# A hand-synchronised two-layer trunk in raw Bass: pooling, attention and gated merge, then PEER top-k search with a 16-slot row-gather ring sharing one SBUF arena

A Trainium2 kernel in raw Bass, reviewed for correctness before it was run.

## The reference

~~~python
import jax, jax.numpy as jnp
from jax import lax
import numpy as np
D_MODEL = 1024
BATCH = 1
SEQ = 256
DEPTH = 2
POOL_WINDOWS = (2, 4, 8, 16)
N_POOL_GROUPS = len(POOL_WINDOWS)
POOL_WIDTH = D_MODEL // 2
POOL_GROUP = POOL_WIDTH // N_POOL_GROUPS
POOL_OUT_GROUP = D_MODEL // N_POOL_GROUPS
ATTN_HEADS = 8
HEAD_DIM = 64
ATTN_WIDTH = ATTN_HEADS * HEAD_DIM
MOBA_BLOCK = 256
MOBA_TOPK = 3
Q_CHUNK = 16
N_BRANCHES = 2
IN_WIDTH = POOL_WIDTH + 3 * ATTN_WIDTH + N_BRANCHES * D_MODEL
PEER_HEADS = 8
PEER_NKEYS = 128
PEER_EXPERTS = PEER_NKEYS * PEER_NKEYS
PEER_QDIM = 256
PEER_HALF = PEER_QDIM // 2
PEER_TOPK = 16
TOKEN_CHUNK = 128
EPS = 1e-6
kernel_name = "hybrid_pool_moba_peer_trunk"
def rmsnorm(x, g):
    xf = x.astype(jnp.float32)
    y = xf * lax.rsqrt(jnp.mean(xf * xf, axis=-1, keepdims=True) + EPS)
    return (y * g.astype(jnp.float32)).astype(x.dtype)
def alibi_slopes(n_heads):
    return jnp.asarray([2.0 ** (-8.0 * (h + 1) / n_heads) for h in range(n_heads)], jnp.float32)
def pool_mixer(p, w_pool, pool_scale):
    B_, S_, _ = p.shape
    pf = p.astype(jnp.float32)
    c = jnp.pad(jnp.cumsum(pf, axis=1), ((0, 0), (1, 0), (0, 0)))
    pos = jnp.arange(S_)
    outs = []
    for gi, w in enumerate(POOL_WINDOWS):
        cg = c[..., gi * POOL_GROUP:(gi + 1) * POOL_GROUP]
        start = jnp.maximum(pos + 1 - w, 0)
        cnt = (pos + 1 - start).astype(jnp.float32)
        win_mean = (cg[:, 1:] - jnp.take(cg, start, axis=1)) / cnt[None, :, None]
        outs.append(win_mean - pf[..., gi * POOL_GROUP:(gi + 1) * POOL_GROUP])
    m = jnp.stack(outs, axis=2)
    y = jnp.einsum('bsgc,gco->bsgo', m, w_pool.astype(jnp.float32)).reshape(B_, S_, D_MODEL)
    return (y * pool_scale.astype(jnp.float32)).astype(p.dtype)
def moba_attention(q, k, v):
    B_, H_, S_, dh = q.shape
    n_blk = -(-S_ // MOBA_BLOCK)
    pad = n_blk * MOBA_BLOCK - S_
    kp = jnp.pad(k, ((0, 0), (0, 0), (0, pad), (0, 0)))
    vp = jnp.pad(v, ((0, 0), (0, 0), (0, pad), (0, 0)))
    k_blocks = kp.reshape(B_, H_, n_blk, MOBA_BLOCK, dh)
    v_blocks = vp.reshape(B_, H_, n_blk, MOBA_BLOCK, dh)
    k_mean = jnp.mean(k_blocks.astype(jnp.float32), axis=3)
    top = min(MOBA_TOPK, n_blk)
    slopes = alibi_slopes(H_)
    scale = dh ** -0.5
    b_ix = jnp.arange(B_)[:, None, None, None]
    h_ix = jnp.arange(H_)[None, :, None, None]
    blk_ids = jnp.arange(n_blk)
    offs = jnp.arange(MOBA_BLOCK)
    def chunk(ci):
        t0 = ci * Q_CHUNK
        qc = lax.dynamic_slice_in_dim(q, t0, Q_CHUNK, axis=2).astype(jnp.float32)
        t = t0 + jnp.arange(Q_CHUNK)
        own = t0 // MOBA_BLOCK
        bscore = jnp.einsum('bhcd,bhnd->bhcn', qc, k_mean)
        bscore = jnp.where(blk_ids < own, bscore, -jnp.inf)
        _, sel = lax.top_k(bscore, top)
        sel_ok = sel < own
        kg = k_blocks[b_ix, h_ix, sel].astype(jnp.float32)
        vg = v_blocks[b_ix, h_ix, sel].astype(jnp.float32)
        s_sel = jnp.einsum('bhcd,bhcjkd->bhcjk', qc, kg) * scale
        dist_sel = t[None, None, :, None, None] - (sel[..., None] * MOBA_BLOCK + offs)
        s_sel = s_sel - slopes[None, :, None, None, None] * dist_sel
        s_sel = jnp.where(sel_ok[..., None], s_sel, -jnp.inf)
        k_own = lax.dynamic_slice_in_dim(kp, own * MOBA_BLOCK, MOBA_BLOCK, axis=2).astype(jnp.float32)
        v_own = lax.dynamic_slice_in_dim(vp, own * MOBA_BLOCK, MOBA_BLOCK, axis=2).astype(jnp.float32)
        dist_own = t[:, None] - (own * MOBA_BLOCK + offs)[None, :]
        s_own = jnp.einsum('bhcd,bhkd->bhck', qc, k_own) * scale
        s_own = s_own - slopes[None, :, None, None] * dist_own
        s_own = jnp.where(dist_own >= 0, s_own, -jnp.inf)
        s_all = jnp.concatenate([s_sel.reshape(B_, H_, Q_CHUNK, top * MOBA_BLOCK), s_own], axis=-1)
        pr = jax.nn.softmax(s_all, axis=-1)
        p_sel = pr[..., :top * MOBA_BLOCK].reshape(B_, H_, Q_CHUNK, top, MOBA_BLOCK)
        p_own = pr[..., top * MOBA_BLOCK:]
        o = (jnp.einsum('bhcjk,bhcjkd->bhcd', p_sel, vg)
             + jnp.einsum('bhck,bhkd->bhcd', p_own, v_own))
        return o.astype(q.dtype)
    out = lax.map(chunk, jnp.arange(S_ // Q_CHUNK))
    return out.transpose(1, 2, 0, 3, 4).reshape(B_, H_, S_, dh)
def peer_ffn(x, w_q, sub_keys, u, v):
    B_, S_, D_ = x.shape
    xt = x.reshape((B_ * S_) // TOKEN_CHUNK, TOKEN_CHUNK, D_)
    def chunk(xc):
        q = (xc @ w_q).reshape(TOKEN_CHUNK, PEER_HEADS, 2, PEER_HALF).astype(jnp.float32)
        s = jnp.einsum('thpd,pkd->thpk', q, sub_keys.astype(jnp.float32))
        sv, si = lax.top_k(s, PEER_TOPK)
        cand = sv[:, :, 0, :, None] + sv[:, :, 1, None, :]
        cand_id = si[:, :, 0, :, None] * PEER_NKEYS + si[:, :, 1, None, :]
        cv, ci = lax.top_k(cand.reshape(TOKEN_CHUNK, PEER_HEADS, PEER_TOPK * PEER_TOPK), PEER_TOPK)
        eid = jnp.take_along_axis(cand_id.reshape(TOKEN_CHUNK, PEER_HEADS, PEER_TOPK * PEER_TOPK), ci, axis=-1)
        g = jax.nn.softmax(cv, axis=-1)
        ug = u[eid].astype(jnp.float32)
        vg = v[eid].astype(jnp.float32)
        act = jax.nn.gelu(jnp.einsum('thkd,td->thk', ug, xc.astype(jnp.float32)))
        y = jnp.einsum('thk,thkd->td', g * act, vg)
        return y.astype(x.dtype)
    return lax.map(chunk, xt).reshape(B_, S_, D_)
def hybrid_layer(x, g_mix, w_in, w_pool, pool_scale, w_attn_up, w_out, g_ffn, w_peer_q, peer_keys, peer_u, peer_v):
    B_, S_, _ = x.shape
    h = rmsnorm(x, g_mix)
    z = h @ w_in
    o1 = POOL_WIDTH
    o2 = o1 + ATTN_WIDTH
    o3 = o2 + ATTN_WIDTH
    o4 = o3 + ATTN_WIDTH
    p, q, k, v, gl = z[..., :o1], z[..., o1:o2], z[..., o2:o3], z[..., o3:o4], z[..., o4:]
    branch_a = pool_mixer(p, w_pool, pool_scale)
    to_heads = lambda t: t.reshape(B_, S_, ATTN_HEADS, HEAD_DIM).transpose(0, 2, 1, 3)
    o = moba_attention(to_heads(q), to_heads(k), to_heads(v))
    branch_b = o.transpose(0, 2, 1, 3).reshape(B_, S_, ATTN_WIDTH) @ w_attn_up
    gates = jax.nn.sigmoid(gl.astype(jnp.float32)).astype(x.dtype)
    merged = gates[..., :D_MODEL] * branch_a + gates[..., D_MODEL:] * branch_b
    x = x + merged @ w_out
    x = x + peer_ffn(rmsnorm(x, g_ffn), w_peer_q, peer_keys, peer_u, peer_v)
    return x
def setup_inputs(seed: int = 0) -> dict:
    key = jax.random.key(seed)
    ks = jax.random.split(key, 14)
    f = jnp.float32
    nrm = lambda k_, shape, s: jax.random.normal(k_, shape, f) * s
    return {
        "x": nrm(ks[0], (BATCH, SEQ, D_MODEL), 1.0),
        "mix_norm": 1.0 + nrm(ks[1], (DEPTH, D_MODEL), 0.02),
        "w_in": nrm(ks[2], (DEPTH, D_MODEL, IN_WIDTH), D_MODEL ** -0.5),
        "w_pool": nrm(ks[3], (DEPTH, N_POOL_GROUPS, POOL_GROUP, POOL_OUT_GROUP), POOL_GROUP ** -0.5),
        "pool_scale": 1.0 + nrm(ks[4], (DEPTH, D_MODEL), 0.02),
        "w_attn_up": nrm(ks[5], (DEPTH, ATTN_WIDTH, D_MODEL), ATTN_WIDTH ** -0.5),
        "w_out": nrm(ks[6], (DEPTH, D_MODEL, D_MODEL), D_MODEL ** -0.5),
        "ffn_norm": 1.0 + nrm(ks[7], (DEPTH, D_MODEL), 0.02),
        "peer_wq": nrm(ks[8], (DEPTH, D_MODEL, PEER_HEADS * PEER_QDIM), D_MODEL ** -0.5),
        "peer_keys": nrm(ks[9], (DEPTH, 2, PEER_NKEYS, PEER_HALF), PEER_HALF ** -0.5),
        "peer_u": nrm(ks[10], (DEPTH, PEER_EXPERTS, D_MODEL), D_MODEL ** -0.5),
        "peer_v": nrm(ks[11], (DEPTH, PEER_EXPERTS, D_MODEL), PEER_HEADS ** -0.5),
        "final_norm": 1.0 + nrm(ks[12], (D_MODEL,), 0.02),
    }
def reference(x, mix_norm, w_in, w_pool, pool_scale, w_attn_up, w_out, ffn_norm, peer_wq, peer_keys, peer_u, peer_v, final_norm):
    for l in range(DEPTH):
        x = hybrid_layer(x, mix_norm[l], w_in[l], w_pool[l], pool_scale[l], w_attn_up[l], w_out[l],
                         ffn_norm[l], peer_wq[l], peer_keys[l], peer_u[l], peer_v[l])
    return rmsnorm(x, final_norm)
_drawn_inputs = setup_inputs
def setup_inputs(seed=0):
    import zlib
    import numpy as np
    out = dict(_drawn_inputs(seed))
    spreads = {}
    factors = {}
    for name, (base, spread) in spreads.items():
        noise = np.random.default_rng([zlib.crc32(name.encode()), seed]).standard_normal(out[name].shape)
        drawn = base * np.exp(spread * noise) if base else spread * noise
        out[name] = __import__('jax').numpy.asarray(drawn.astype(out[name].dtype))
    for name, factor in factors.items():
        out[name] = (out[name] * factor).astype(out[name].dtype)
    return out
~~~

## The kernel

A first version; none has passed the check yet.

The kernel runs both layers inside one hardware loop, with each engine's program written by hand and ordered by counting semaphores. PE results go through two rings of four PSUM banks, one emptied by ScalarE and one by VectorE, while weights stream through three SBUF slots. With 256 tokens and a block of 256, MoBA reduces to causal ALiBi attention, so only the own block is computed. PEER expert rows are gathered by GpSimd into sixteen slots that reuse the SBUF of the attention intermediates, and the gather for the first token tile overlaps the expert search for the second.

~~~python
from contextlib import ExitStack
import numpy as np
import concourse.bass as bass
from concourse import mybir
F32 = mybir.dt.float32
U32 = mybir.dt.uint32
ALU = mybir.AluOpType
ACT = mybir.ActivationFunctionType
AX = mybir.AxisListType
P = 128
S = 256
NT = S // P
D = 1024
KC = D // P
HEADS, DH = 8, 64
WINDOWS = (2, 4, 8, 16)
NG = len(WINDOWS)
GOUT = D // NG
AW = HEADS * DH
NA = AW // P
PH, NK, TOPK = 8, 128, 16
NHP = 2 * PH
HK = PH * TOPK
EXPERTS = NK * NK
EPS = 1e-6
LOWEST = -3.0e38
MASKED = -1.0e30
CW = 512
IN_CHUNKS, OUT_CHUNKS, PQ_CHUNKS = 8, 2, 4
W_SLOTS = 3
RING = 16
HALF = RING // 2
KEYS_ALL = P + 2 * P
C_ID = 0
C_IOTA = C_ID + P
C_DIST = C_IOTA + TOPK
C_BAND = C_DIST + KEYS_ALL
C_ALL = C_BAND + NG * NT * S
def constants():
    c = np.zeros((P, C_ALL), np.float32)
    c[:, C_ID:C_ID + P] = np.eye(P, dtype=np.float32)
    c[:, C_IOTA:C_IOTA + TOPK] = np.arange(TOPK)
    q, k = np.arange(P)[:, None], np.arange(S)[None, :]
    dist = c[:, C_DIST:C_DIST + KEYS_ALL]
    dist[:, :P] = np.where(k[:, :P] <= q, k[:, :P] - q, MASKED)
    dist[:, P:] = np.where(k <= q + P, k - q - P, MASKED)
    band = c[:, C_BAND:].reshape(P, NG, NT, S)
    t = np.arange(S)
    for g, w in enumerate(WINDOWS):
        src = np.arange(S)[:, None]
        inside = (src <= t) & (src > t - w)
        m = np.where(inside, 1.0 / np.minimum(t + 1, w), 0.0) - (src == t)
        band[:, g] = m.reshape(NT, P, S).transpose(1, 0, 2)
    return c
def build(nc, consts, x, mix_norm, w_in, w_pool, pool_scale, w_attn_up, w_out, ffn_norm, peer_wq,
          peer_keys, peer_u, peer_v, final_norm, out):
    depth = mix_norm.shape[0]
    u_rows = peer_u.rearrange("l n d -> (l n) d")
    v_rows = peer_v.rearrange("l n d -> (l n) d")
    with ExitStack() as ctx:
        def sb(name, shape, dt=F32):
            return ctx.enter_context(nc.sbuf_tensor(name, shape, dt))
        sems = []
        def sem(name):
            s = ctx.enter_context(nc.semaphore(name))
            sems.append(s)
            return s
        cst = sb("cst", [P, C_ALL])
        ident = cst[:, C_ID:C_ID + P]
        iota16 = cst[:, C_IOTA:C_IOTA + TOPK]
        dist = cst[:, C_DIST:C_DIST + KEYS_ALL]
        band = cst[:, C_BAND:].rearrange("p (g a t) -> p g a t", g=NG, a=NT)
        xs = sb("xs", [P, NT, D])
        h = sb("h", [P, NT, D])
        hT = sb("hT", [P, KC, S])
        gmix = sb("gmix", [P, D])
        gffn = sb("gffn", [P, D])
        pscale = sb("pscale", [P, D])
        wpool = sb("wpool", [P, NG, GOUT])
        keys = sb("keys", [P, 2, P])
        keysT = sb("keysT", [P, 2, NK])
        wring = sb("wring", [P, W_SLOTS, KC, CW])
        acc = sb("acc", [P, 2, D])
        cand = sb("cand", [P, PH, TOPK * TOPK])
        tmp = cand[:, 0:4, :].rearrange("p (a b) n -> p a (b n)", a=2)
        sv = sb("sv", [P, NHP, TOPK])
        si = sb("si", [P, NHP, TOPK], U32)
        sif = sb("sif", [P, NHP, TOPK])
        cv = sb("cv", [P, PH, TOPK])
        ci = sb("ci", [P, HK], U32)
        cab = sb("cab", [P, 2, HK], U32)
        cabf = sb("cabf", [P, 2, HK])
        picked = sb("picked", [P, 2, HK])
        gsum = sb("gsum", [P, PH])
        prob = sb("prob", [P, NT, HK])
        expert = sb("expert", [P, NT, HK], U32)
        stage = sb("stage", [P, 2, HALF], U32)
        dots = sb("dots", [P, HK])
        g1 = sb("g1", [P, HK])
        g2 = sb("g2", [P, HK])
        wgt = sb("wgt", [P, HK])
        base = sb("base", [P, 1])
        stat = sb("stat", [P, 3, NT])
        smax = sb("smax", [P, HEADS, NT])
        ssum = sb("ssum", [P, HEADS, NT])
        srec = sb("srec", [P, HEADS, NT])
        shared = sb("shared", [P, NT * NHP * NK])
        wup = shared[:, 0:NA * D].rearrange("p (c n) -> p c n", c=NA)
        score = shared[:, :].rearrange("p (t a k) -> p t a k", t=NT, a=NHP)
        arena = sb("arena", [P, RING * D])
        ring = arena[:, :].rearrange("p (r d) -> p r d", r=RING)
        at = [0]
        def part(n):
            at[0] += n
            return arena[:, at[0] - n:at[0]]
        gates = part(NT * 2 * D).rearrange("p (t n) -> p t n", t=NT)
        soft = part(HEADS * KEYS_ALL).rearrange("p (h n) -> p h n", h=HEADS)
        softT = part(HEADS * KEYS_ALL).rearrange("p (h n) -> p h n", h=HEADS)
        p_sb = part(NT * CW).rearrange("p (t n) -> p t n", t=NT)
        v_sb = part(NT * CW).rearrange("p (t n) -> p t n", t=NT)
        qT = part(NA * S).rearrange("p (c n) -> p c n", c=NA)
        kT = part(NA * S).rearrange("p (c n) -> p c n", c=NA)
        mT = part(NG * S).rearrange("p (c n) -> p c n", c=NG)
        oT = part(NA * S).rearrange("p (c n) -> p c n", c=NA)
        pqT = arena[:, 0:NHP * S].rearrange("p (a n) -> p a n", a=NHP)
        abank = [ctx.enter_context(nc.psum_tensor(f"abank{i}", [P, CW], F32)) for i in range(4)]
        vbank = [ctx.enter_context(nc.psum_tensor(f"vbank{i}", [P, CW], F32)) for i in range(4)]
        x_in = sem("x_in")
        cst_in = sem("cst_in")
        small_in = sem("small_in")
        w_landed = [sem(f"w_landed{i}") for i in range(W_SLOTS)]
        w_used = sem("w_used")
        a_full, a_done = sem("a_full"), sem("a_done")
        v_full, v_done = sem("v_full"), sem("v_done")
        ssq_done = sem("ssq_done")
        rinv_done = sem("rinv_done")
        rstd_done = sem("rstd_done")
        h_done = sem("h_done")
        smax_done = sem("smax_done")
        exp_done = sem("exp_done")
        soft_done = sem("soft_done")
        merged_done = sem("merged_done")
        x_mixed = sem("x_mixed")
        top_shift = sem("top_shift")
        top_exp = sem("top_exp")
        expert_done = sem("expert_done")
        gelu_in = sem("gelu_in")
        tanh_done = sem("tanh_done")
        acc_step = sem("acc_step")
        dve_step = sem("dve_step")
        act_step = sem("act_step")
        slot_used = sem("slot_used")
        staged = sem("staged")
        stage_seen = sem("stage_seen")
        base_set = sem("base_set")
        out_in = sem("out_in")
        row_landed = [ctx.enter_context(nc.semaphore(f"row_landed{i}")) for i in range(RING)]
        GROUPS = HK // RING
        PHASES = 2 * NT
        with nc.Block() as block:
            @block.sync
            def _(sp):
                sp.dma_start(xs[:, :, :], x[0].rearrange("(t p) d -> p t d", p=P)).then_inc(x_in, 16)
                sp.dma_start(cst[:, :], consts).then_inc(cst_in, 16)
                sp.wait_ge(x_in, 16)
                sp.wait_ge(cst_in, 16)
            @block.vector
            def _(dve):
                dve.memset(base[:, :], 0.0).then_inc(base_set, 1)
                dve.wait_ge(base_set, 1)
        for s in sems:
            nc.sync.sem_clear(s)
        nc.all_engine_barrier()
        with nc.Fori(0, depth) as layer:
            block_ctx = nc.Block()
            block = block_ctx.__enter__()
            @block.sync
            def _(sp):
                lay = bass.ds(layer, 1)
                def bcast(row):
                    return row.to_broadcast([P, D])
                def chunk(c):
                    if c < IN_CHUNKS:
                        w, n = w_in, c
                    elif c < IN_CHUNKS + OUT_CHUNKS:
                        w, n = w_out, c - IN_CHUNKS
                    else:
                        w, n = peer_wq, c - IN_CHUNKS - OUT_CHUNKS
                    if c >= W_SLOTS:
                        sp.wait_ge(w_used, c - W_SLOTS + 1)
                    sp.dma_start(wring[:, c % W_SLOTS, :, :],
                                 w[lay, :, n * CW:(n + 1) * CW].rearrange("l (k p) n -> p (l k) n", p=P)
                                 ).then_inc(w_landed[c % W_SLOTS], 16)
                sp.dma_start(gmix[:, :], bcast(mix_norm[lay, :])).then_inc(small_in, 16)
                for c in range(W_SLOTS):
                    chunk(c)
                sp.dma_start(gffn[:, :], bcast(ffn_norm[lay, :])).then_inc(small_in, 16)
                sp.dma_start(pscale[:, :], bcast(pool_scale[lay, :])).then_inc(small_in, 16)
                sp.dma_start(wpool[:, :, :], w_pool[lay, :, :, :].rearrange("l g c o -> c (l g) o")).then_inc(small_in, 16)
                sp.dma_start(keys[:, :, :], peer_keys[lay, :, :, :].rearrange("l a n d -> n (l a) d")).then_inc(small_in, 16)
                sp.dma_start(wup, w_attn_up[lay, :, :].rearrange("l (c p) n -> p (l c) n", p=P)).then_inc(small_in, 16)
                for c in range(W_SLOTS, IN_CHUNKS + OUT_CHUNKS + PQ_CHUNKS):
                    chunk(c)
            @block.gpsimd
            def _(pool):
                for t in range(NT):
                    pool.wait_ge(expert_done, t + 1)
                    for side, rows in enumerate((u_rows, v_rows)):
                        phase = 2 * t + side
                        with pool.Fori(0, GROUPS) as i:
                            for half in range(2):
                                n = i * RING + half * HALF + phase * HK
                                pool.wait_ge(slot_used, n + HALF)
                                pool.tensor_copy(stage[:, half, :],
                                                 expert[:, t, bass.ds(i * RING + half * HALF, HALF)]
                                                 ).then_inc(staged, 1)
                                pool.wait_ge(staged, phase * 2 * GROUPS + 2 * i + half + 1)
                                pool.sem_inc(stage_seen, 1)
                                for r in range(HALF):
                                    slot = half * HALF + r
                                    pool.indirect_dma_start(
                                        ring[:, slot, :], None, rows,
                                        bass.IndirectOffsetOnAxis(ap=stage[:, half, r:r + 1], axis=0)
                                    ).then_inc(row_landed[slot], 16)
            @block.scalar
            def _(act):
                job = [0]
                def empty(dst, src_of, func=ACT.Copy, scale=1.0):
                    n = job[0]
                    job[0] += 1
                    act.wait_ge(a_full, n + 1)
                    act.activation(dst, src_of(abank[n % 4]), func, scale=scale).then_inc(a_done, 1)
                def norm(n):
                    for t in range(NT):
                        act.activation(h[:, t, :], xs[:, t, :], ACT.Square,
                                       accum_out=stat[:, 0, t:t + 1]).then_inc(ssq_done, 1)
                    act.wait_ge(rinv_done, n)
                    act.activation(stat[:, 2, :], stat[:, 1, :], ACT.Sqrt).then_inc(rstd_done, 1)
                def blocks(bank):
                    return bank[:, :].rearrange("p (k n) -> p k n", n=P)
                def pair(bank):
                    return bank[:, :].rearrange("p (k n) -> p k n", n=S)
                norm(1)
                act.wait_ge(small_in, 6 * 16)
                empty(keysT[:, :, :], lambda b: blocks(b)[:, 0:2, :])
                for t in range(NT):
                    empty(hT[:, 0:4, t * P:(t + 1) * P], blocks)
                for j in (0, 2):
                    empty(qT[:, j:j + 2, :], pair, scale=DH ** -0.5)
                for j in (0, 2):
                    empty(kT[:, j:j + 2, :], pair)
                for c in range(2 * D // CW):
                    for t in range(NT):
                        empty(gates[:, t, c * CW:(c + 1) * CW], lambda b: b[:, :], ACT.Sigmoid)
                for hd in range(HEADS):
                    act.wait_ge(smax_done, 2 * (hd + 1))
                    act.activation(soft[:, hd, 0:P], soft[:, hd, 0:P], ACT.Exp,
                                   bias=smax[:, hd, 0:1], accum_out=ssum[:, hd, 0:1]).then_inc(exp_done, 1)
                    act.activation(soft[:, hd, P:], soft[:, hd, P:], ACT.Exp,
                                   bias=smax[:, hd, 1:2], accum_out=ssum[:, hd, 1:2]).then_inc(exp_done, 1)
                for hd in range(HEADS):
                    empty(softT[:, hd, :], lambda b: b[:, 0:KEYS_ALL])
                for t in range(NT):
                    empty(hT[:, 0:4, t * P:(t + 1) * P], blocks)
                act.wait_ge(x_mixed, NT * 2)
                norm(2)
                for t in range(NT):
                    empty(hT[:, 0:4, t * P:(t + 1) * P], blocks)
                for a in range(0, NHP, 2):
                    empty(pqT[:, a:a + 2, :], pair)
                for t in range(NT):
                    for a in range(0, NHP, 4):
                        empty(score[:, t, a:a + 4, :], blocks)
                for t in range(NT):
                    act.wait_ge(top_shift, t + 1)
                    act.activation(prob[:, t, :], prob[:, t, :], ACT.Exp).then_inc(top_exp, 1)
                for t in range(NT):
                    act.wait_ge(gelu_in, t + 1)
                    act.activation(g2[:, :], g1[:, :], ACT.Tanh,
                                   scale=(2.0 / np.pi) ** 0.5).then_inc(tanh_done, 1)
            @block.tensor
            def _(pe):
                count = {"a": 0, "v": 0}
                banks = {"a": (abank, a_full, a_done), "v": (vbank, v_full, v_done)}
                def claim(kind):
                    bank, _, done = banks[kind]
                    n = count[kind]
                    if n >= 4:
                        pe.wait_ge(done, n - 3)
                    return bank[n % 4]
                def filled(kind, ins):
                    ins.then_inc(banks[kind][1], 1)
                    count[kind] += 1
                    return count[kind]
                def turn(src):
                    for half, kind in enumerate("av"):
                        b = claim(kind)
                        for j in range(4):
                            k = 4 * half + j
                            ins = pe.transpose(b[:, j * P:(j + 1) * P], src[:, k * P:(k + 1) * P], ident)
                        filled(kind, ins)
                def hT_ready():
                    pe.wait_ge(a_done, count["a"])
                    pe.wait_ge(v_done, count["v"])
                def weights(c):
                    pe.wait_ge(w_landed[c % W_SLOTS], 16 * (c // W_SLOTS + 1))
                    return wring[:, c % W_SLOTS]
                def rows_by(c, t, kind):
                    w, b = weights(c), claim(kind)
                    for k in range(KC):
                        ins = pe.matmul(b[:, :], hT[:, k, t * P:(t + 1) * P], w[:, k, :],
                                        start=(k == 0), stop=(k == KC - 1))
                    return filled(kind, ins)
                def cols_by(c, j, kind):
                    w, b = weights(c), claim(kind)
                    for m in range(2):
                        for k in range(KC):
                            ins = pe.matmul(b[:, m * S:(m + 1) * S], w[:, k, (j + m) * P:(j + m + 1) * P],
                                            hT[:, k, :], start=(k == 0), stop=(k == KC - 1))
                    return filled(kind, ins)
                def through(c):
                    pe.drain().then_inc(w_used, 1)
                pe.wait_ge(small_in, 6 * 16)
                b = claim("a")
                for a in range(2):
                    ins = pe.transpose(b[:, a * P:(a + 1) * P], keys[:, a, :], ident)
                filled("a", ins)
                for t in range(NT):
                    pe.wait_ge(h_done, t + 1)
                    turn(h[:, t, :])
                hT_ready()
                for t in range(NT):
                    p_done = rows_by(0, t, "v")
                through(0)
                for j in (0, 2):
                    cols_by(1, j, "a")
                through(1)
                for j in (0, 2):
                    k_done = cols_by(2, j, "a")
                through(2)
                for t in range(NT):
                    v_ready = rows_by(3, t, "v")
                through(3)
                pe.wait_ge(v_done, p_done)
                for g in range(0, NG, 2):
                    b = claim("v")
                    for m in range(2):
                        for s in range(NT):
                            ins = pe.matmul(b[:, m * S:(m + 1) * S], p_sb[:, s, (g + m) * P:(g + m + 1) * P],
                                            band[:, g + m, s, :], start=(s == 0), stop=(s == NT - 1))
                    m_done = filled("v", ins)
                pe.wait_ge(a_done, k_done)
                for hd in range(HEADS):
                    o, c = (hd % 2) * DH, hd // 2
                    b = claim("v")
                    pe.matmul(b[:, 0:P], qT[o:o + DH, c, 0:P], kT[o:o + DH, c, 0:P], start=True, stop=True)
                    ins = pe.matmul(b[:, P:KEYS_ALL], qT[o:o + DH, c, P:S], kT[o:o + DH, c, :],
                                    start=True, stop=True)
                    filled("v", ins)
                    rows_by(4 + hd // 2, hd % 2, "a")
                    if hd % 2 == 1:
                        through(4 + hd // 2)
                for t in range(NT):
                    for g in range(0, NG, 2):
                        b = claim("v")
                        for m in range(2):
                            ins = pe.matmul(b[:, m * GOUT:(m + 1) * GOUT], mT[:, g + m, t * P:(t + 1) * P],
                                            wpool[:, g + m, :], start=True, stop=True)
                        filled("v", ins)
                for hd in range(HEADS):
                    pe.wait_ge(soft_done, 2 * (hd + 1))
                    b = claim("a")
                    for m in range(3):
                        ins = pe.transpose(b[:, m * P:(m + 1) * P], soft[:, hd, m * P:(m + 1) * P], ident)
                    softT_done = filled("a", ins)
                    if hd % 2 == 1:
                        pe.wait_ge(a_done, softT_done)
                        b = claim("v")
                        for e in (hd - 1, hd):
                            o = (e % 2) * DH
                            val = [v_sb[:, s, e * DH:(e + 1) * DH] for s in range(NT)]
                            pe.matmul(b[o:o + DH, 0:P], val[0], softT[:, e, 0:P], start=True, stop=True)
                            pe.matmul(b[o:o + DH, P:S], val[0], softT[:, e, P:2 * P], start=True, stop=False)
                            ins = pe.matmul(b[o:o + DH, P:S], val[1], softT[:, e, 2 * P:], start=False, stop=True)
                        o_done = filled("v", ins)
                pe.wait_ge(v_done, o_done)
                for t in range(NT):
                    for n in range(2):
                        b = claim("v")
                        for c in range(NA):
                            ins = pe.matmul(b[:, :], oT[:, c, t * P:(t + 1) * P], wup[:, c, n * CW:(n + 1) * CW],
                                            start=(c == 0), stop=(c == NA - 1))
                        filled("v", ins)
                for t in range(NT):
                    pe.wait_ge(merged_done, 2 * (t + 1))
                    turn(h[:, t, :])
                hT_ready()
                for c in range(OUT_CHUNKS):
                    for t in range(NT):
                        rows_by(IN_CHUNKS + c, t, "v")
                    through(IN_CHUNKS + c)
                for t in range(NT):
                    pe.wait_ge(h_done, NT + t + 1)
                    turn(h[:, t, :])
                hT_ready()
                for c in range(PQ_CHUNKS):
                    for j in (0, 2):
                        pq_done = cols_by(IN_CHUNKS + OUT_CHUNKS + c, j, "a")
                    through(IN_CHUNKS + OUT_CHUNKS + c)
                pe.wait_ge(a_done, pq_done)
                for t in range(NT):
                    for a in range(0, NHP, 4):
                        b = claim("a")
                        for m in range(4):
                            ins = pe.matmul(b[:, m * NK:(m + 1) * NK], pqT[:, a + m, t * P:(t + 1) * P],
                                            keysT[:, (a + m) % 2, :], start=True, stop=True)
                        filled("a", ins)
            @block.vector
            def _(dve):
                job = [0]
                steps = [0]
                a_jobs_before_scores = 1 + NT + 2 + 2 + 4 * NT + HEADS + NT + NT + NHP // 2
                def bank():
                    dve.wait_ge(v_full, job[0] + 1)
                    return vbank[job[0] % 4]
                def emptied(ins):
                    ins.then_inc(v_done, 1)
                    job[0] += 1
                def step(ins):
                    ins.then_inc(dve_step, 1)
                    steps[0] += 1
                def settle():
                    dve.wait_ge(dve_step, steps[0])
                def blocks(b):
                    return b[:, :].rearrange("p (k n) -> p k n", n=P)
                def norm(n, gain):
                    dve.wait_ge(ssq_done, NT * n)
                    step(dve.tensor_scalar(stat[:, 1, :], stat[:, 0, :], 1.0 / D, EPS, ALU.mult, ALU.add))
                    settle()
                    dve.reciprocal(stat[:, 1, :], stat[:, 1, :]).then_inc(rinv_done, 1)
                    dve.wait_ge(rstd_done, n)
                    for t in range(NT):
                        dve.scalar_tensor_tensor(out=h[:, t, :], in0=xs[:, t, :], scalar=stat[:, 2, t:t + 1],
                                                 in1=gain[:, :], op0=ALU.mult, op1=ALU.mult).then_inc(h_done, 1)
                def turned():
                    for t in range(NT):
                        emptied(dve.tensor_copy(hT[:, 4:8, t * P:(t + 1) * P], blocks(bank())))
                dve.memset(tmp[:, 0, 0:2], 0.0).then_inc(slot_used, RING)
                dve.wait_ge(slot_used, RING)
                dve.wait_ge(small_in, 6 * 16)
                norm(1, gmix)
                turned()
                for t in range(NT):
                    emptied(dve.tensor_copy(p_sb[:, t, :], bank()[:, :]))
                for t in range(NT):
                    emptied(dve.tensor_copy(v_sb[:, t, :], bank()[:, :]))
                for g in range(0, NG, 2):
                    emptied(dve.tensor_copy(mT[:, g:g + 2, :], bank()[:, :].rearrange("p (k n) -> p k n", n=S)))
                for hd in range(HEADS):
                    slope = 2.0 ** (-8.0 * (hd + 1) / HEADS)
                    emptied(dve.scalar_tensor_tensor(out=soft[:, hd, :], in0=dist, scalar=slope,
                                                     in1=bank()[:, 0:KEYS_ALL], op0=ALU.mult, op1=ALU.add))
                    dve.wait_ge(v_done, job[0])
                    for t, (lo, hi) in enumerate(((0, P), (P, KEYS_ALL))):
                        dve.tensor_reduce(smax[:, hd, t:t + 1], soft[:, hd, lo:hi], AX.X, ALU.max,
                                          negate=True).then_inc(smax_done, 1)
                def gate(t, side, n):
                    lo = side * D + n * CW
                    return gates[:, t, lo:lo + CW]
                for t in range(NT):
                    for n in range(2):
                        cols = slice(n * CW, (n + 1) * CW)
                        emptied(dve.tensor_tensor(h[:, t, cols], bank()[:, :], pscale[:, cols], ALU.mult))
                        dve.wait_ge(v_done, job[0])
                        dve.wait_ge(a_done, 1 + NT + 2 + 2 + 4 * NT)
                        step(dve.tensor_tensor(h[:, t, cols], h[:, t, cols], gate(t, 0, n), ALU.mult))
                for hd in range(HEADS):
                    dve.wait_ge(exp_done, 2 * (hd + 1))
                    step(dve.reciprocal(srec[:, hd, :], ssum[:, hd, :]))
                    settle()
                    for t, (lo, hi) in enumerate(((0, P), (P, KEYS_ALL))):
                        dve.tensor_scalar(soft[:, hd, lo:hi], soft[:, hd, lo:hi], srec[:, hd, t:t + 1], None,
                                          ALU.mult).then_inc(soft_done, 1)
                for c in range(NA):
                    emptied(dve.tensor_copy(oT[:, c, :], bank()[:, 0:S]))
                for t in range(NT):
                    for n in range(2):
                        cols = slice(n * CW, (n + 1) * CW)
                        if 2 * t + n >= 2:
                            dve.wait_ge(merged_done, 2 * t + n - 1)
                        emptied(dve.tensor_tensor(tmp[:, n, :], bank()[:, :], gate(t, 1, n), ALU.mult))
                        dve.wait_ge(v_done, job[0])
                        dve.tensor_tensor(h[:, t, cols], h[:, t, cols], tmp[:, n, :],
                                          ALU.add).then_inc(merged_done, 1)
                turned()
                for c in range(OUT_CHUNKS):
                    cols = slice(c * CW, (c + 1) * CW)
                    for t in range(NT):
                        job[0] += 1
                        dve.wait_ge(v_full, job[0])
                        dve.tensor_tensor(xs[:, t, cols], xs[:, t, cols], vbank[(job[0] - 1) % 4][:, :],
                                          ALU.add).then_inc(x_mixed, 1)
                        dve.wait_ge(x_mixed, c * NT + t + 1)
                        dve.engine_nop().then_inc(v_done, 1)
                norm(2, gffn)
                turned()
                def search(vals, idxs, data, n):
                    for r in range(n):
                        step(dve.max(vals(r)[:, 0:8], data(r)))
                    settle()
                    for r in range(n):
                        step(dve.max_index(idxs(r)[:, 0:8], vals(r)[:, 0:8], data(r)))
                    settle()
                    for r in range(n):
                        step(dve.match_replace(data(r), vals(r)[:, 0:8], data(r), LOWEST))
                    settle()
                    for r in range(n):
                        step(dve.max(vals(r)[:, 8:16], data(r)))
                    settle()
                    for r in range(n):
                        step(dve.max_index(idxs(r)[:, 8:16], vals(r)[:, 8:16], data(r)))
                    settle()
                def choose(t):
                    dve.wait_ge(a_done, a_jobs_before_scores + (t + 1) * NHP // 4)
                    search(lambda r: sv[:, r, :], lambda r: si[:, r, :], lambda r: score[:, t, r, :], NHP)
                    halves = sv[:, :, :].rearrange("p (h a) i -> p h a i", a=2)
                    sums = cand[:, :, :].rearrange("p h (i j) -> p h i j", i=TOPK)
                    first = halves[:, :, 0, :].unsqueeze(3).to_broadcast([P, PH, TOPK, TOPK])
                    second = halves[:, :, 1, :].unsqueeze(2).to_broadcast([P, PH, TOPK, TOPK])
                    step(dve.tensor_tensor(sums, first, second, ALU.add))
                    step(dve.tensor_copy(sif[:, :, :], si[:, :, :]))
                    settle()
                    search(lambda r: cv[:, r, :], lambda r: ci[:, r * TOPK:(r + 1) * TOPK],
                           lambda r: cand[:, r, :], PH)
                    p3 = prob[:, t, :].rearrange("p (h k) -> p h k", h=PH)
                    dve.tensor_tensor(p3, cv[:, :, :], cv[:, :, 0:1].to_broadcast([P, PH, TOPK]),
                                      ALU.subtract).then_inc(top_shift, 1)
                    step(dve.tensor_scalar(cab[:, 0, :], ci[:, :], 4, None, ALU.logical_shift_right))
                    step(dve.tensor_scalar(cab[:, 1, :], ci[:, :], TOPK - 1, None, ALU.bitwise_and))
                    settle()
                    step(dve.tensor_copy(cabf[:, :, :], cab[:, :, :]))
                    settle()
                    hot = cand[:, :, :].rearrange("p h (k i) -> p (h k) i", i=TOPK)
                    hot4 = cand[:, :, :].rearrange("p h (k i) -> p h k i", i=TOPK)
                    ids = sif[:, :, :].rearrange("p (h a) i -> p h a i", a=2)
                    for a in range(2):
                        step(dve.tensor_tensor(hot, cabf[:, a, :].unsqueeze(2).to_broadcast([P, HK, TOPK]),
                                               iota16.unsqueeze(1).to_broadcast([P, HK, TOPK]), ALU.is_equal))
                        settle()
                        step(dve.tensor_tensor(hot4, hot4,
                                               ids[:, :, a, :].unsqueeze(2).to_broadcast([P, PH, TOPK, TOPK]),
                                               ALU.mult))
                        settle()
                        step(dve.tensor_reduce(picked[:, a, :], hot, AX.X, ALU.add))
                        settle()
                    step(dve.scalar_tensor_tensor(out=picked[:, 0, :], in0=picked[:, 0, :], scalar=float(NK),
                                                  in1=picked[:, 1, :], op0=ALU.mult, op1=ALU.add))
                    settle()
                    dve.tensor_scalar(expert[:, t, :], picked[:, 0, :], base[:, 0:1], None,
                                      ALU.add).then_inc(expert_done, 1)
                    dve.wait_ge(top_exp, t + 1)
                    step(dve.tensor_reduce(gsum[:, :], p3, AX.X, ALU.add))
                    settle()
                    step(dve.reciprocal(gsum[:, :], gsum[:, :]))
                    settle()
                    step(dve.tensor_tensor(p3, p3, gsum[:, :].unsqueeze(2).to_broadcast([P, PH, TOPK]),
                                           ALU.mult))
                    settle()
                def landed(phase, i, slot):
                    dve.wait_ge(row_landed[slot], layer * (16 * PHASES * GROUPS) + i * 16
                                + (16 * (phase * GROUPS + 1)))
                def u_pass(t):
                    with dve.Fori(0, GROUPS) as i:
                        for slot in range(RING):
                            landed(2 * t, i, slot)
                            dve.scalar_tensor_tensor(
                                out=ring[:, slot, :], in0=ring[:, slot, :], scalar=1.0, in1=h[:, t, :],
                                op0=ALU.mult, op1=ALU.mult,
                                accum_out=dots[:, bass.ds(i * RING + slot, 1)]).then_inc(slot_used, 1)
                def weigh(t):
                    dve.wait_ge(slot_used, RING + (2 * t + 1) * HK)
                    step(dve.tensor_tensor(g1[:, :], dots[:, :], dots[:, :], ALU.mult))
                    settle()
                    step(dve.tensor_scalar(g1[:, :], g1[:, :], 0.044715, 1.0, ALU.mult, ALU.add))
                    settle()
                    dve.tensor_tensor(g1[:, :], g1[:, :], dots[:, :], ALU.mult).then_inc(gelu_in, 1)
                    step(dve.scalar_tensor_tensor(out=wgt[:, :], in0=dots[:, :], scalar=0.5, in1=prob[:, t, :],
                                                  op0=ALU.mult, op1=ALU.mult))
                    step(dve.memset(acc[:, 0, :], 0.0))
                    settle()
                    dve.wait_ge(tanh_done, t + 1)
                    step(dve.scalar_tensor_tensor(out=wgt[:, :], in0=g2[:, :], scalar=1.0, in1=wgt[:, :],
                                                  op0=ALU.add, op1=ALU.mult))
                    settle()
                def v_pass(t):
                    step0 = 1 + t * HK
                    with dve.Fori(0, GROUPS) as i:
                        for slot in range(RING):
                            landed(2 * t + 1, i, slot)
                            dve.wait_ge(acc_step, i * RING + (step0 + slot))
                            dve.scalar_tensor_tensor(
                                out=acc[:, (slot + 1) % 2, :], in0=ring[:, slot, :],
                                scalar=wgt[:, bass.ds(i * RING + slot, 1)], in1=acc[:, slot % 2, :],
                                op0=ALU.mult, op1=ALU.add).then_inc(acc_step, 1)
                            dve.engine_nop().then_inc(slot_used, 1)
                    dve.wait_ge(acc_step, step0 + HK)
                    step(dve.tensor_tensor(xs[:, t, :], xs[:, t, :], acc[:, 0, :], ALU.add))
                    settle()
                for t in range(NT):
                    choose(t)
                dve.sem_inc(acc_step, 1)
                for t in range(NT):
                    u_pass(t)
                    weigh(t)
                    v_pass(t)
                step(dve.tensor_scalar(base[:, :], base[:, :], float(EXPERTS), None, ALU.add))
                settle()
            block_ctx.__exit__(None, None, None)
            for s in sems:
                nc.sync.sem_clear(s)
            nc.all_engine_barrier()
        with nc.Block() as block:
            @block.sync
            def _(sp):
                sp.dma_start(gmix[:, :], final_norm.unsqueeze(0).to_broadcast([P, D])).then_inc(small_in, 16)
                for t in range(NT):
                    sp.wait_ge(h_done, t + 1)
                    sp.dma_start(out[0, t * P:(t + 1) * P, :], h[:, t, :]).then_inc(out_in, 16)
                sp.wait_ge(out_in, 16 * NT)
            @block.scalar
            def _(act):
                for t in range(NT):
                    act.activation(h[:, t, :], xs[:, t, :], ACT.Square,
                                   accum_out=stat[:, 0, t:t + 1]).then_inc(ssq_done, 1)
                act.wait_ge(rinv_done, 1)
                act.activation(stat[:, 2, :], stat[:, 1, :], ACT.Sqrt).then_inc(rstd_done, 1)
            @block.vector
            def _(dve):
                dve.wait_ge(ssq_done, NT)
                dve.tensor_scalar(stat[:, 1, :], stat[:, 0, :], 1.0 / D, EPS, ALU.mult,
                                  ALU.add).then_inc(dve_step, 1)
                dve.wait_ge(dve_step, 1)
                dve.reciprocal(stat[:, 1, :], stat[:, 1, :]).then_inc(rinv_done, 1)
                dve.wait_ge(small_in, 16)
                dve.wait_ge(rstd_done, 1)
                for t in range(NT):
                    dve.scalar_tensor_tensor(out=h[:, t, :], in0=xs[:, t, :], scalar=stat[:, 2, t:t + 1],
                                             in1=gmix[:, :], op0=ALU.mult, op1=ALU.mult).then_inc(h_done, 1)
_INS = ["x", "mix_norm", "w_in", "w_pool", "pool_scale", "w_attn_up", "w_out", "ffn_norm", "peer_wq",
        "peer_keys", "peer_u", "peer_v", "final_norm"]
def kernel(**inputs):
    import concourse.bacc as bacc
    from concourse.bass_utils import run_bass_kernel_spmd
    nc = bacc.Bacc("TRN2", target_bir_lowering=False, num_devices=1)
    arrays, args = {}, []
    for name, a in [("consts", constants())] + [(n, inputs[n]) for n in _INS]:
        a = np.ascontiguousarray(a)
        arrays[f"in_{name}"] = a
        args.append(nc.dram_tensor(f"in_{name}", a.shape, mybir.dt.from_np(a.dtype), kind="ExternalInput").ap())
    out = nc.dram_tensor("trunk_out", (1, S, D), F32, kind="ExternalOutput").ap()
    build(nc, *args, out)
    r = run_bass_kernel_spmd(nc, [arrays], core_ids=[0])
    return r.results[0]["trunk_out"]
~~~

## The check

The check is the build for the chip, then a run in the instruction-level simulator with its race detector on. The run must end, and the outputs must be finite and agree with the reference within bounds. The ways it can end:

A. it passes
B. a data race: two accesses to the same memory (SBUF, PSUM or DRAM) that nothing orders, a PSUM bank conflict among them
C. a semaphore race: a wait that different increments can meet, or an increment or clear that is not ordered with a wait and can change what the wait sees
D. deadlock or hang: instructions wait on each other for ever, whether the build finds the cycle, the simulator stops, or the run times out
E. NaN or inf turns up in an output or on the way
F. wrong values: finite, but they differ from the reference by more than the check allows
G. a read of memory that was never written or still holds another tile's data, or an access out of bounds
H. the build refuses the kernel: no space, an operand or instruction that the hardware rules do not allow, or a check of the builder such as low-precision accumulation
I. the chip stops the program with an error

## The review, before the run

**Arena reuse (highest risk).** `ring` covers the whole arena, 16 × 1024 floats. `pqT = arena[:, 0:NHP * S]` is 4096 floats, which is exactly ring slots 0 to 3.
- The readers of `pqT` are the PE score matmuls, for t=0 and then t=1.
- The first writers of slots 0 to 3 after that are the gathers. They start after `pool.wait_ge(expert_done, t + 1)`, `wait_ge(slot_used, n + HALF)` and `staged`.
- For t=0 the `slot_used` wait is 8, and the opening memset already gave 16. `staged` is Pool's own. Only `expert_done >= 1` can order the gather.
- `expert_done` reaches 1 inside `choose(0)`, which waited for `a_done >= 35 + 4 = 39`. That covers A-bank jobs 0 to 38, the t=0 scores.
- The t=1 scores are jobs 39 to 42. They read `pqT[:, a + m, 128:256]`, and only `choose(1)` waits for their `a_done` (43).
- PE's `claim` for job 39 needs only `a_done >= 36`. Nothing carries the completion of jobs 39 to 42 to Pool before its first gather.

So PE reads of `pqT` and DMA writes of slots 0 to 3 are unordered. In practice `choose(0)` is long and PE probably finishes first, so values would likely be right. That is timing, not a dependency.

**Same-engine ordering (weaker doubts).**
- `dve.engine_nop().then_inc(slot_used, 1)` in `v_pass` frees a slot without first waiting for the multiply-add's `acc_step`. The `x_mixed` site does wait before its nop. This leans on in-order completion.
- The `expert` write reads `picked[:, 0, :]` and counts only on `expert_done`, which VectorE never waits on directly before `choose(1)` rewrites `picked`.

**PSUM.** Eight banks are used.
- A jobs: keys 1, turn 2, q 2, k 2, gates 8, softT 8, turns 2+2, pq 8, scores 8. ScalarE empties them in the same order.
- V jobs: 2, p 2, v 2, pool 2, heads 8, wpool 4, o 4, up 4, turn 2, out 4, turn 2. VectorE's order matches.
- Reuse waits on `done >= n - 3`. Accumulation groups sharing a bank run one after another, which meets the PSUM page's zero-region rule.

**Weights and small loads.** Chunk c waits for `w_used >= c - 2`, and `w_landed` is 16 per use, so the counts agree. In the layer loop `small_in` is six DMAs and every wait is for 96.

**Gather ring.** Each slot has its own semaphore. `row_landed` is not cleared, and the `layer * 512` term equals 4 phases × 8 groups × 16. `slot_used` at `weigh` is 16+128 and then 16+384, correct. A `stage` half is rewritten only after its previous rows landed and were consumed. `acc_step` starts at 1 and gains 128 per tile, correct.

**Other intermediates.** PE waits before reading `hT`, `qT`/`kT`, `softT` and `oT`. `v_sb` and `mT` are covered by later V claims (`v_done >= 6` and `>= 8`). `shared` goes from `wup` to `score` after the up-projection. `tmp` reuse is guarded by `merged_done`.

**Deadlock.** No cycle found. Gates, exp, normalisation and transposes proceed in compatible orders.

**Build.** Declared SBUF is about 212,384 bytes per partition against about 208 KiB, so it fits narrowly. A compute increment of 16 on the memset is unusual and might be refused. The broadcast patterns have at most three free dimensions.

**Semaphore clears.** They rely on Block exit joining the engines. The last `w_used` and `slot_used` increments have no explicit waiter.

**Values.** With one block, the selected branch has zero weight, so causal attention is right. ALiBi sign, pool band, candidate index split, layer base and tanh GELU agree with the reference. `MASKED` stays finite and exponentiates to 0. No unwritten read was found.

The least trust goes to the `pqT`/`ring` overlap guarded only by `expert_done`.

A 6%, B 66%, C 7%, D 2%, E 1%, F 4%, G 1%, H 12%, I 1%.
Forecast: B.

## The result

The version failed with a data race.

~~~text
RaceCondition: Single-core race (core 0)
WRITE(arena) without proper synchronization with prior op READ(arena) which is PE instruction #483, but this WRITE is only synchronized with PE instructions through #482. The current op is SDMA packets on SWDGE queue 0 (qPoolDynamic) engines 0,1,2,3,4,5,6,7,8,9,10,11,12,13,14,15 (#0 on engine 0).
Prior Instruction I-1339 :  PE Matmult wait:S[a_done]>=36 out=[dt.float32@abank3_set:[[512, 128], [1, 128]]] in=[dt.float32@keysT_set:[[256, 128], [1, 128]], dt.float32@arena_set+128:[[16384, 128], [1, 128]]] start_tensor_calc=True stop_tensor_calc=True tile_size=(128, 128) tile_position=(0, 0) 
Current Instruction I-266 :  PL DMACopy out=[dt.float32@arena_set:[[16384, 128], [1, 1024]]] in=[dt.float32@in_peer_u_set:[[1024, 32768], [1, 1024]], dt.uint32@stage_set:[[16, 128], [1, 1]], R[Pool_last_index_264]] queue=qPoolDynamic mode=Copy oob_is_err=True cce_op=AluOpType.bypass single_packet=False ant_dge_precooked=False  update:S[row_landed0]+=16
~~~

## The repair

A later version passed the same check. Against the failing version:

~~~diff
--- before.py
+++ after.py
@@ -156,6 +156,9 @@
         out_in = sem("out_in")
         row_landed = [ctx.enter_context(nc.semaphore(f"row_landed{i}")) for i in range(RING)]
         GROUPS = HK // RING
+        A_GATES = 1 + NT + NA // 2 + NA // 2 + NT * 2 * D // CW
+        A_SCORES = A_GATES + HEADS + 2 * NT + NHP // 2
+        A_ALL = A_SCORES + NT * NHP // 4
         PHASES = 2 * NT
         with nc.Block() as block:
             @block.sync
@@ -203,6 +206,7 @@
                     chunk(c)
             @block.gpsimd
             def _(pool):
+                pool.wait_ge(a_done, A_ALL)
                 for t in range(NT):
                     pool.wait_ge(expert_done, t + 1)
                     for side, rows in enumerate((u_rows, v_rows)):
@@ -419,7 +423,6 @@
             def _(dve):
                 job = [0]
                 steps = [0]
-                a_jobs_before_scores = 1 + NT + 2 + 2 + 4 * NT + HEADS + NT + NT + NHP // 2
                 def bank():
                     dve.wait_ge(v_full, job[0] + 1)
                     return vbank[job[0] % 4]
@@ -472,7 +475,7 @@
                         cols = slice(n * CW, (n + 1) * CW)
                         emptied(dve.tensor_tensor(h[:, t, cols], bank()[:, :], pscale[:, cols], ALU.mult))
                         dve.wait_ge(v_done, job[0])
-                        dve.wait_ge(a_done, 1 + NT + 2 + 2 + 4 * NT)
+                        dve.wait_ge(a_done, A_GATES)
                         step(dve.tensor_tensor(h[:, t, cols], h[:, t, cols], gate(t, 0, n), ALU.mult))
                 for hd in range(HEADS):
                     dve.wait_ge(exp_done, 2 * (hd + 1))
@@ -521,7 +524,7 @@
                         step(dve.max_index(idxs(r)[:, 8:16], vals(r)[:, 8:16], data(r)))
                     settle()
                 def choose(t):
-                    dve.wait_ge(a_done, a_jobs_before_scores + (t + 1) * NHP // 4)
+                    dve.wait_ge(a_done, A_SCORES + (t + 1) * NHP // 4)
                     search(lambda r: sv[:, r, :], lambda r: si[:, r, :], lambda r: score[:, t, r, :], NHP)
                     halves = sv[:, :, :].rearrange("p (h a) i -> p h a i", a=2)
                     sums = cand[:, :, :].rearrange("p h (i j) -> p h i j", i=TOPK)
~~~

## Which parts matter

Each of these was run through the same check:

- only the part of the repair at lines 159 to 159 (from `PHASES = 2 * NT`) of the failing version: failed with a data race, as before
- the repair without its part at lines 206 to 206 (from `for t in range(NT):`) of the failing version: failed with a data race, as before
- the repair without its part at lines 422 to 422 (from `a_jobs_before_scores = 1 + NT + 2 + 2 + 4 * NT + HEADS + NT + NT + NHP`) of the failing version: passed the check
- the repair without its part at lines 475 to 475 (from `dve.wait_ge(a_done, 1 + NT + 2 + 2 + 4 * NT)`) of the failing version: passed the check

## Why

**The overlap.** Two views name the same SBUF bytes. `pqT = arena[:, 0:NHP * S]` covers floats 0 to 4095 of each row of `arena`, and `ring` cuts the same row into slots of 1024 floats. Slots 0 to 3 are therefore `pqT`, with four of its sixteen groups in each slot.

**The reader.** The A-bank jobs before the scores number 1 + 2 + 2 + 2 + 8 + 8 + 2 + 2 + 8 = 35, so the scores are jobs 35 to 42. Jobs 35 to 38 belong to t=0 and jobs 39 to 42 to t=1.

The tool's prior instruction fits the first matmul of job 39:
- It writes `abank3`, and 39 % 4 = 3.
- It waits for `a_done` >= 36, which is `n - 3`.
- It reads `arena_set+128`, which is `pqT[:, 0, 128:256]`, the t=1 columns.

**The writer.** The current instruction gathers 1024 floats from `peer_u` to `arena` offset 0 and raises `row_landed0`, so it fills slot 0. It is the t=0 gather, because a t=1 gather would first need `expert_done` at 2. That comes only after `choose(1)` has waited for `a_done` 43.

**What ordered them.** Pool waits with `pool.wait_ge(expert_done, t + 1)`, which is 1 for t=0. VectorE raises it in `choose(0)`, which waited for `a_done` >= 35 + 4 = 39.
- That value means ScalarE has emptied jobs 0 to 38, so Pool knows of PE only up to the end of job 38. This agrees with the message's "only synchronized with PE instructions through #482", where #483 is the matmul that opens job 39.
- The other Pool waits add nothing. `slot_used` starts at 16 from a memset early in the block, and `staged` is raised by Pool itself.
- Jobs 40 to 42 have the same gap against slots 1 to 3 by the same arithmetic. The printed message shows only job 39.

**The repair.** The line that removes the fault is `pool.wait_ge(a_done, A_ALL)` before Pool's loop.
- `A_ALL` is 35 + 2 * 16 // 4 = 43. ScalarE raises `a_done` for job 42 only after PE has signalled that job, and PE's matmuls complete in program order. Every read of `pqT` is then finished before the first gather.
- The wait stands inside the layer loop, and `a_done` is in `sems`, cleared at the end of each trip. It therefore applies to both layers.
- It is a true dependency and not a silencing of the check. PE and ScalarE need nothing from Pool to reach 43, so it adds no cycle, and the t=0 gathers can still overlap the rest of `choose(1)`.

**What the runs decide.** With only the new constants, the kernel still raced. With everything except the Pool wait, it still raced. So, within this repair, the wait is necessary, together with the definition of `A_ALL` that it names.

Leaving the old `a_jobs_before_scores` definition in place passed, and so did leaving the old literal in the gates wait. That literal equals `A_GATES`, 15. The change in `choose` swaps one name for another of the same value, 35, and has no bearing on the race; it was not run on its own. A single added line, `pool.wait_ge(a_done, a_jobs_before_scores + 8)` with that name moved to a shared scope, should do the same (not run).

**Not settled.** No run shows whether the gather ever actually overtakes the t=1 score matmuls, or whether any output value was wrong.

## On a chip

Harm is possible: no wait, drain or barrier orders the t=1 score matmuls before the t=0 gather, so a gather that landed early would put expert rows under the t=1 queries and could change which experts those tokens select. The Trainium skill, in "Trainium Architecture — The Big Picture", calls unsynchronised access to the same memory a real hazard. `choose(0)` is long and job 39 needs only `a_done` 36, so PE would probably finish first, but no timing or chip run is shown.

## The review in hindsight

The review was right in both place and letter. The deciding step was to treat `pqT` and ring slots 0 to 3 as the same bytes and then convert the semaphore value into job numbers: "That covers A-bank jobs 0 to 38, the t=0 scores." Comparing that with the t=1 readers, jobs 39 to 42, left four jobs that no wait of Pool's covered. The tool's `a_done` >= 36, `abank3` and `arena_set+128` match job 39 exactly.

It also rejected the two other Pool waits with reasons and did not let the length of `choose(0)` stand in for an order.

Its side doubts did not decide anything. The repaired version passed with the `engine_nop` increment in `v_pass`, the memset increment of 16 and the narrow SBUF total unchanged. The 12% placed on a build refusal rested partly on that memset, and the build accepted its increment of 16.

## What to carry to other kernels

When one buffer is a second view of another, list every reader and writer of the old view and find, for each, the wait that orders it before the first write into the new view by each engine or queue that writes there. Turn each semaphore value into the last job it proves finished: here 39 proved the first token tile's reads, while 43 was needed. A signal that one tile is ready does not show that a shared operand is free when a later tile still reads it. A long stretch of work in between is not an order, and the race detector does not accept it as one.
